# A change to a kernel

A Trainium2 kernel in raw Bass. Each change is traced through the code before it is run; then its result is given, and at the end why.

## The inputs

From the reference program:

~~~python
D_MODEL = 1024
BATCH = 1
SEQ = 512
DEPTH = 2
GRID_W = 64
CTX_LEN = 256
EPS = 1e-6
RET_HEADS = 8
RET_DV = D_MODEL // RET_HEADS
RET_DK = RET_DV // 2
RET_CHUNK = 128
ROPE_BASE = 10000.0
CONF_WIDTH = D_MODEL // 2
CONF_TAPS = 31
HY_WIDTH = D_MODEL // 2
HY_ORDER = 2
HY_SHORT_TAPS = 3
HY_BANDS = 16
HY_EMB = 2 * HY_BANDS + 1
HY_HIDDEN = 64
HY_DECAY_SHORT_PCT = 0.3
HY_DECAY_LONG_PCT = 1.5
HY_DECAY_TARGET = 1e-2
PEER_HEADS = 8
PEER_NKEYS = 128
PEER_EXPERTS = PEER_NKEYS * PEER_NKEYS
PEER_DKEY = D_MODEL // PEER_HEADS
PEER_TOPK = 16
PEER_TOKEN_BLOCK = 128
N_BRANCH = 3
OFF_Q = 0
OFF_K = OFF_Q + RET_HEADS * RET_DK
OFF_V = OFF_K + RET_HEADS * RET_DK
OFF_G = OFF_V + RET_HEADS * RET_DV
OFF_CONF = OFF_G + RET_HEADS * RET_DV
OFF_HY = OFF_CONF + 2 * CONF_WIDTH
OFF_GATE = OFF_HY + (HY_ORDER + 1) * HY_WIDTH
IN_COLS = OFF_GATE + N_BRANCH * D_MODEL
kernel_name = "hybrid_retention_conformer_hyena_peer_dit"
~~~

The reference program's inputs, by name, type and shape:

~~~text
x: float32 [1, 512, 1024]
c: float32 [1, 1024]
ctx: float32 [1, 256, 1024]
c_ctx: float32 [1024]
ada_w: float32 [2, 1024, 6144]
ada_b: float32 [2, 6144]
norm1_g: float32 [2, 1024]
norm2_g: float32 [2, 1024]
w_in: float32 [2, 1024, 8704]
ret_decay_logit: float32 [2, 2, 8]
ret_gn_g: float32 [2, 1024]
w_br_ret: float32 [2, 1024, 1024]
conf_dw_w: float32 [2, 31, 512]
conf_dw_b: float32 [2, 512]
conf_ln_g: float32 [2, 512]
conf_ln_b: float32 [2, 512]
w_br_conf: float32 [2, 512, 1024]
hy_short_w: float32 [2, 3, 1536]
hy_short_b: float32 [2, 1536]
hy_w1: float32 [2, 33, 64]
hy_b1: float32 [2, 64]
hy_freq: float32 [2, 64]
hy_w2: float32 [2, 64, 64]
hy_b2: float32 [2, 64]
hy_w3: float32 [2, 64, 2048]
hy_b3: float32 [2, 2048]
hy_bias: float32 [2, 2, 512]
w_br_hy: float32 [2, 512, 1024]
w_out: float32 [2, 1024, 1024]
peer_wq: float32 [2, 1024, 1024]
peer_keys: float32 [2, 8, 2, 128, 64]
peer_u: float32 [2, 16384, 1024]
peer_v: float32 [2, 16384, 1024]
final_g: float32 [1024]
~~~

## The kernel

This version passes the check below. Parts that the changes do not touch are left out, as marked.

~~~python
import math
from contextlib import ExitStack
import numpy as np
import concourse.bass as bass
from concourse import mybir
F32 = mybir.dt.float32
U32 = mybir.dt.uint32
F32R = mybir.dt.float32r
ALU = mybir.AluOpType
ACT = mybir.ActivationFunctionType
AX = mybir.AxisListType
ds = bass.ds
P = 128
D = 1024
KC = D // P
SEQ, CTX = 512, 256
DEPTH = 2
# ... lines 18 to 24 left out
NK = 128
TOPK = 16
NMIX, NQ = 92, 8
# ... lines 28 to 34 left out
NPAR = _at
class Count:
    def __init__(self, nc, stack, name):
        self.sem = stack.enter_context(nc.semaphore(name))
        self.base = 0
    def at(self, n):
# ... lines 41 to 47 stand in the diff
        M0 = -(-(14208 + NPAR + 265) // 8) * 8
        kept = stack.enter_context(nc.sbuf_tensor("kept", [P, M0], F32))
        sb_at = nc.sbuf_base - 4 * M0
# ... lines 51 to 57 stand in the diff
        blocks_done = new("blocks_done")
        bank_free = new("bank_free")
        gate_ready = new("gate_ready")
        consts_in = new("consts_loaded")
        store_done = new("store_done")
        pe_a, pe_b = new("pe_first"), new("pe_second")
        dve_a, dve_b, dve_c = new("dve_first"), new("dve_second"), new("dve_third")
        act_a, act_b = new("act_first"), new("act_second")
# ... lines 66 to 74 left out
        gates_in = [new("gates_loaded_0"), new("gates_loaded_1")]
        rows_in = [new(f"expert_rows_loaded_{k}") for k in range(6)]
        gate_stored = [new("gate_half_stored_0"), new("gate_half_stored_1")]
# ... lines 78 to 83 stand in the diff
        def area(at, *shape):
            n = int(np.prod(shape))
            v = flat(at, n)
            if len(shape) == 2:
                v = v.rearrange("p (a b) -> p a b", b=shape[1])
            if len(shape) == 3:
                v = v.rearrange("p (a b c) -> p a b c", b=shape[1], c=shape[2])
            return v
        T_OF = {"X": SEQ, "C": CTX}
# ... lines 93 to 98 left out
        ident, rotate, mean_d, mean_c, mean_h, ones, iota = (mats[:, n, :] for n in range(7))
# ... lines 100 to 111 left out
            a, n = PCOL[name]
            return pars[:, a:a + n]
# ... lines 114 to 124 stand in the diff
        place = [0]
        def v_block(l, i):
            return peer_uv[l * NK * P + i * P:l * NK * P + (i + 1) * P, D:2 * D]
        def block_of(entry):
            kind, l, n = entry
# ... lines 130 to 132 left out
        def load_ahead(eng, n):
            at, j = place[0] + 4, 0
            ahead = order[at:at + n]
            while j < len(ahead):
                kind, l, first = ahead[j]
# ... lines 138 to 140 left out
                if kind != "peer" and whole > 4:
                    with eng.Fori(0, whole // 4) as i:
                        for k in range(4):
                            eng.wait_ge(blocks_done.sem, blocks_done.at(4 * i + (j + k + 1)))
# ... lines 145 to 173 left out
        def act_round(act, x, hi):
            for kc in range(x.shape[1]):
                act.activation(hi[:, kc, :], x[:, kc, :], ACT.Copy).then_inc(act_a.sem, 1)
# ... lines 177 to 181 left out
        def act_round_block(act, hi2, j, n, k):
            act.wait_ge(loaded[k % 4].sem, loaded[k % 4].at(4 * j + (16 * (k // 4) + 16)))
            act.wait_ge(blocks_done.sem, blocks_done.at(j + (k - 1)))
            act.activation(hi2[:, k % 2, :], ring[:, k % 4, :], ACT.Copy).then_inc(block_hi.sem, 1)
        def dve_rest_block(dve, hi2, n, k):
# ... lines 187 to 196 stand in the diff
                        finish(i, k)
            for k in range(4):
# ... lines 199 to 201 left out
        def pe_split_linear(pe, hi2, first, n0, n, x, T):
            with pe.Fori(0, n // 4) as i:
                for k in range(4):
                    pe.wait_ge(block_lo.sem, block_lo.at(4 * i + (n0 + k + 1)))
                    pe.wait_ge(bank_free.sem, bank_free.at(4 * i + (first + k + 1)))
                    for kc in range(KC):
                        c = slice(kc * P, (kc + 1) * P)
# ... lines 209 to 214 stand in the diff
                for k in range(4):
                    sp.dma_start(ring[:, k, :], ada[0, k]).then_inc(loaded[k].sem, 16)
                sp.dma_start(res_flat["X"], xT).then_inc(consts_in.sem, 16)
                sp.dma_start(res_flat["C"], ctxT).then_inc(consts_in.sem, 16)
                sp.dma_start(mats.rearrange("p a b -> p (a b)"), k_mats).then_inc(consts_in.sem, 16)
                sp.dma_start(cs.rearrange("p a b -> p (a b)"), cT).then_inc(consts_in.sem, 16)
                sp.dma_start(fin_g, final_g).then_inc(consts_in.sem, 16)
                sp.wait_ge(consts_in.sem, consts_in.at(80))
            @block.scalar
            def _(act):
                act.wait_ge(consts_in.sem, consts_in.at(80))
                act.activation(cs_sig, cs, ACT.Sigmoid).then_inc(act_a.sem, 1)
            @block.vector
            def _(dve):
                dve.memset(eps, EPS)
                dve.memset(lt[:, 0, :], 0.0).then_inc(bank_free.sem, 4)
                dve.wait_ge(act_a.sem, act_a.at(1))
                dve.tensor_tensor(cs, cs, cs_sig, ALU.mult)
# ... lines 233 to 271 left out
                def _(sp):
                    load_ahead(sp, 48)
                @block.tensor
                def _(pe):
                    with pe.Fori(0, 4) as i:
                        pe_ada(pe, 3 * i)
                @block.scalar
                def _(act):
                    with act.Fori(0, 4) as i:
                        act_ada(act, 3 * i)
                @block.vector
                def _(dve):
                    dve_ada(dve)
# ... lines 285 to 288 left out
                def _(sp):
                    sp.dma_start(pars, par[l]).then_inc(consts_in.sem, 16)
                @block.scalar
                def _(act):
                    act.wait_ge(dve_a.sem, dve_a.at(1))
                    act.activation(lt[:, 1, :], lt[:, 0, :], ACT.Exp).then_inc(act_a.sem, 1)
# ... lines 295 to 478 left out
        def stage_norm(s, norm, dst, rs):
# ... lines 480 to 496 left out
                def _(pe):
                    for kc in range(KC):
                        pe.wait_ge(act_a.sem, act_a.at(kc + 1))
                        last = pe.matmul(ps[:, 7, 0:T], mean_d, dst[:, kc, :], start=kc == 0, stop=kc == KC - 1)
                    last.then_inc(pe_a.sem, 1)
                @block.vector
                def _(dve):
                    dve.wait_ge(root_ready.sem, root_ready.at(1))
                    dve.reciprocal(rs, rs)
                    dve.drain()
                    for kc in range(KC):
                        dve.tensor_tensor(dst[:, kc, :], res[s][:, kc, :], rs, ALU.mult).then_inc(dve_a.sem, 1)
# ... lines 509 to 512 left out
        def places(s):
# ... lines 514 to 533 left out
            m["branch_split"] = (split_tensor("hc_hi" + s, r + 2048, 4, T), split_tensor("hc_lo" + s, b + 20600, 4, T),
# ... lines 535 to 541 stand in the diff
            off = 0 if full else 4
# ... lines 543 to 552 stand in the diff
                    pe_split_linear(pe, hi2, 0, 0, n_qk, (u_hi, u_lo), T)
                    with pe.Fori(0, 2) as i:
                        for k in range(4):
                            pe.wait_ge(loaded[k].sem, loaded[k].at(16 * i + (4 * n_qk + 16)))
                            pe.wait_ge(bank_free.sem, bank_free.at(4 * i + (n_qk + k + 1)))
# ... lines 558 to 565 left out
                def _(act):
                    def rounder(first, n0):
                        return lambda j, k: act_round_block(act, hi2, j + first, n0, k)
                    def sigmoid(first):
                        def finish(i, k):
                            act.wait_ge(blocks_done.sem, blocks_done.at(4 * i + (first + k + 1)))
                            act.wait_ge(bank_free.sem, bank_free.at(4 * i + (first + k + 1)))
                            act.activation(tmp[:, k, :], ps[:, k, 0:T], ACT.Sigmoid).then_inc(gate_ready.sem, 1)
# ... lines 574 to 584 left out
                def _(dve):
                    def rest(n0):
                        return lambda j, k: dve_rest_block(dve, hi2, j + n0, k)
                    def keep_qk(i, k):
                        dve.wait_ge(blocks_done.sem, blocks_done.at(4 * i + (k + 1)))
                        dve.tensor_copy(qk[:, ds(4 * T * i + (off + k) * T, T)], ps[:, k, 0:T]).then_inc(bank_free.sem, 1)
                    def keep_v(i, k):
                        dve.wait_ge(blocks_done.sem, blocks_done.at(4 * i + (n_qk + k + 1)))
                        dve.tensor_copy(v[:, :, ds(4 * P * i + k * P, P)],
                                        ps[:, k, 0:T].rearrange("p (a b) -> p a b", b=P)).then_inc(bank_free.sem, 1)
                    def keep_g(i, k):
# ... lines 596 to 600 left out
                    def keep_glu(i, k):
                        if k % 2:
                            dve.wait_ge(gate_ready.sem, gate_ready.at(2 * i + (8 + (k + 1) // 2)))
                            dve.tensor_tensor(cp_flat[:, ds(2 * cstep * i + (k // 2) * cstep + HALF, T)],
# ... lines 605 to 625 stand in the diff
                        dve.tensor_copy(ctx_k, qk[:, 4 * T:8 * T].rearrange("p (a b) -> p a b", b=T))
# ... lines 627 to 632 stand in the diff
            block_lo.add(total - 8)
            streamed(total, total)
        def stage_rope(m):
# ... lines 636 to 638 left out
            with nc.Block() as block:
                @block.sync
                def _(sp):
                    sp.dma_start(cos, k_rope[0]).then_inc(consts_in.sem, 16)
                    sp.dma_start(sin, k_rope[1]).then_inc(consts_in.sem, 16)
                @block.tensor
                def _(pe):
                    for n in range(8):
                        if n >= 2:
                            pe.wait_ge(dve_a.sem, dve_a.at(n - 1))
                        pe.matmul(ps[:, n % 2, :], rotate, qk[:, n * 512:(n + 1) * 512], start=True, stop=True)\
                          .then_inc(pe_a.sem, 1)
                @block.vector
                def _(dve):
                    dve.wait_ge(consts_in.sem, consts_in.at(32))
                    for n in range(8):
                        x = qk[:, n * 512:(n + 1) * 512]
                        dve.wait_ge(pe_a.sem, pe_a.at(n + 1))
# ... lines 657 to 663 left out
        def stage_retention(s, m):
# ... lines 665 to 699 left out
            with nc.Block() as block:
                @block.sync
                def _(sp):
                    sp.dma_start(lag, k_dec).then_inc(consts_in.sem, 16)
                    sp.dma_start(decc.rearrange("p a b -> p (a b)"), k_decc).then_inc(consts_in.sem, 16)
                @block.scalar
                def _(act):
                    def exponentials(x, c):
                        act.wait_ge(exponents.sem, exponents.at(x + (c + 1)))
                        table = tables[c % 2]
# ... lines 710 to 735 left out
                def _(pe):
# ... lines 737 to 742 left out
                    def step(x, c):
# ... lines 744 to 747 left out
                        def score(j):
                            kind, jt = tiles[j]
# ... lines 750 to 769 left out
                def _(dve):
# ... lines 771 to 806 left out
                    def step(x, c):
                        if c % 2 == 0:
                            stage_pair(x, c)
                        table, table_c = tables[c % 2], tables_c[c % 2]
# ... lines 811 to 838 left out
        def stage_conformer(s, m):
# ... lines 840 to 854 left out
                def _(sp):
                    sp.dma_start(m["fwd"].rearrange("p a b c -> p (a b c)"), m["k_dft"][0]).then_inc(consts_in.sem, 16)
                    load_ahead(sp, 16)
# ... lines 858 to 949 left out
            act_a.add(2)
# ... lines 951 to 957 stand in the diff
            hs_flat = area(a, 12 * T)
# ... lines 959 to 962 left out
            fwd, k_dft = m["fwd"], m["k_dft"]
# ... lines 964 to 972 stand in the diff
                            sp.wait_ge(dve_a.sem, dve_a.at(1))
                        sp.dma_start(spec.rearrange("p k r c -> p (k r c)"), spec_d[SEG[s], o, :, 0:nt * 1024])\
# ... lines 975 to 985 stand in the diff
                            dve.tensor_tensor(y[:, k, 0, :], zr, spec[:, k, 0, :], ALU.mult)
# ... lines 987 to 990 left out
                            dve.tensor_tensor(y[:, k, 0, :], y[:, k, 0, :], tmp[:, 0, :], ALU.subtract)
# ... lines 992 to 1004 stand in the diff
                    with pe.Fori(0, 2) as o:
                        pe.wait_ge(dve_c.sem, dve_c.at(4 * o))
                        for n in range(nt):
                            for c in range(4):
                                last = pe.transpose(ps[:, n % 4, c * P:(c + 1) * P], z[:, c, n * P:(n + 1) * P], ident)
                            last.then_inc(pe_a.sem, 1)
# ... lines 1011 to 1021 left out
                        for c in range(4):
                            for k in range(nt):
                                for r in range(2):
                                    last = pe.matmul(ps[:, c, 0:T], y[:, k, r, c * P:(c + 1) * P], inv[:, k, r, :],
# ... lines 1026 to 1038 stand in the diff
            part = area(m["rest"] + 8192, 4, T)
# ... lines 1040 to 1046 stand in the diff
                @block.tensor
                def _(pe):
                    def merge_block(i, n):
                        k, c, kind = n % 4, n // 3, n % 3
# ... lines 1051 to 1074 left out
                def _(act):
                    def gate(i, n):
                        if n % 3 < 2:
                            c, kind = n // 3, n % 3
# ... lines 1079 to 1091 left out
                def _(dve):
# ... lines 1093 to 1106 left out
                    for i in range(2):
                        for n in range(12):
                            if 12 * i + n < 23:
# ... lines 1110 to 1115 stand in the diff
            block_hi.add(24)
            block_lo.add(24)
            streamed(24, 24)
        def stage_linear(s, x, split, evacuate):
            T = T_OF[s]
            x_hi, x_lo, hi2 = split
            with nc.Block() as block:
                @block.sync
                def _(sp):
                    load_ahead(sp, 8)
                @block.tensor
                def _(pe):
                    pe.wait_ge(dve_a.sem, dve_a.at(1))
                    pe_split_linear(pe, hi2, 0, 0, 8, (x_hi, x_lo), T)
                @block.scalar
                def _(act):
                    act_round(act, x, x_hi)
                    skewed(act, 8, lambda j, k: act_round_block(act, hi2, j, 0, k), lambda i, k: None, False, False)
                @block.vector
                def _(dve):
                    def keep(i, k):
                        dve.wait_ge(blocks_done.sem, blocks_done.at(4 * i + (k + 1)))
                        evacuate(dve, i, k).then_inc(bank_free.sem, 1)
                    dve_rest(dve, x, x_hi, x_lo, 0)
                    skewed(dve, 8, lambda j, k: dve_rest_block(dve, hi2, j, k), keep, False, False)
# ... lines 1141 to 1146 left out
        def stage_out(s, m):
            T = T_OF[s]
            def add(dve, i, k):
                x = res_flat[s][:, ds(4 * T * i + k * T, T)]
                gate = mod_flat[:, ds(8 * i + (2 * (16 + k) + SEG[s]), 1)]
                return dve.scalar_tensor_tensor(x, ps[:, k, 0:T], gate, x, ALU.mult, ALU.add)
# ... lines 1153 to 1166 stand in the diff
        gate_half = [area(M0 + 12288 + 8192 * h, NK, 64) for h in range(2)]
        qp = area(M0 + 28672, 8 * SEQ)
        keys_sb = area(M0 + 32768, 8, 256)
# ... lines 1170 to 1184 stand in the diff
            top_i = area(small + 1280, 8, 2, TOPK)
            top_u = top_i.bitcast(U32)
# ... lines 1187 to 1192 left out
            row_f = area(small + 2944, 128)
            total = area(small + 3328, 8)
            picked_t = area(small, 3, 128)
            at_i, at_j, weight = (picked_t[:, n, :] for n in range(3))
# ... lines 1197 to 1203 stand in the diff
            hot_i, hot_j = ([area(at + 512 * n, 4, NK) for at in (M0 + 4096, M0 + 5120, a + 5120)] for n in range(2))
            q3 = qp[:, 0:8 * T].rearrange("p (h t) -> p h t", t=T)
# ... lines 1206 to 1209 left out
            with nc.Block() as block:
                @block.sync
                def _(sp):
                    sp.dma_start(keys_sb.rearrange("p a b -> p (a b)"), keys[l]).then_inc(consts_in.sem, 16)
                    def store(t, half):
                        sp.wait_ge(act_b.sem, act_b.at(CHUNKS * t + 16 * half + 16))
                        sp.dma_start(gate_d[:, :, P * t + 64 * half:P * t + 64 * half + 64].rearrange("i p t -> p i t"),
                                     gate_half[half]).then_inc(gate_stored[half].sem, 16)
# ... lines 1218 to 1276 left out
                def _(act):
# ... lines 1278 to 1291 left out
                    def keep(t, n):
                        half, at = n // 16, 4 * (n % 16)
# ... lines 1294 to 1318 left out
                def _(dve):
# ... lines 1320 to 1425 left out
                    def weights(out):
                        return dve.tensor_tensor(out, best, total.unsqueeze(2).broadcast_to([P, 8, TOPK]), ALU.mult)
                    dve.memset(by_row[:, :, 4:7, 0:4], LOW)
                    for n in range(dense):
# ... lines 1430 to 1441 stand in the diff
            for c in gate_stored:
                c.add(16 * dense)
# ... lines 1444 to 1459 left out
        v_ring_hi = split_tensor("v_ring_hi", M0 + 12288, 2, 1024)
        w_hi = split_tensor("w_hi", M0 + 14336, 2, TD)
# ... lines 1462 to 1510 stand in the diff
            def walk(eng, step):
# ... lines 1512 to 1522 left out
            with nc.Block() as block:
# ... lines 1524 to 1552 left out
                def _(pool):
                    for q in range(NK * G):
                        if q >= NBUF:
                            pool.wait_ge(rows_free.sem, rows_free.at(q - NBUF + 1))
                        pool.indirect_dma_start(rows[q % NBUF], None, peer_uv,
                                                bass.IndirectOffsetOnAxis(ap=row_id[q % G][:, q // G:q // G + 1], axis=0))\
                            .then_inc(rows_in[q % NBUF].sem, 16)
# ... lines 1560 to 1613 left out
                def _(dve):
# ... lines 1615 to 1622 left out
                    def weigh(b, k):
                        if k % 2 == 0:
                            half = (k // 2) % 2
                            dve.wait_ge(gates_in[half].sem, gates_in[half].at(4 * b + 16))
# ... lines 1627 to 1635 left out
                    def row_of(k, g):
                        return (G * k + g) % NBUF
                    def dots(b, k):
                        for g in range(G):
# ... lines 1640 to 1646 stand in the diff
                        dve.wait_ge(gelu_ready.sem, gelu_ready.at(b + (k + 1)))
                        here = slice(G * k, G * k + G)
# ... lines 1649 to 1651 left out
                        for g in range(G):
                            dve.scalar_tensor_tensor(o_rows[g], rows[row_of(k, g)][:, D:2 * D], slot_w[:, G * k + g:G * k + g + 1],
                                                     o_rows[g], ALU.mult, ALU.add).then_inc(rows_free.sem, 1)
# ... lines 1655 to 1671 left out
            for g in gates_in:
                g.add(16 * NK // 4)
            for q in range(NBUF):
# ... lines 1675 to 1682 stand in the diff
                    for q in range(DENSE):
                        act.activation(dense_rows[q], ps[:, 2 * q:2 * q + 2, :].rearrange("p a b -> p (a b)"), ACT.Copy)\
                           .then_inc(act_a.sem, 1)
                @block.tensor
                def _(pe):
                    pe.wait_ge(act_a.sem, act_a.at(DENSE))
                    for n, (s, tiles) in enumerate(parts):
                        for kc in range(KC):
# ... lines 1691 to 1694 left out
                            last.then_inc(pe_a.sem, 1)
                @block.vector
                def _(dve):
                    for n, (s, tiles) in enumerate(parts):
                        for kc in range(KC):
                            dve.wait_ge(pe_a.sem, pe_a.at(KC * n + kc + 1))
                            x = res[s][:, kc, :]
                            dve.scalar_tensor_tensor(x, ps[:, kc, 0:T_OF[s]], mod[:, 40 + kc, SEG[s]:SEG[s] + 1], x,
                                                     ALU.mult, ALU.add).then_inc(dve_a.sem, 1)
# ... lines 1704 to 1717 stand in the diff
        stage_ada()
        for l in range(DEPTH):
            last = l == DEPTH - 1
            stage_modulation(l)
            if not last:
                stage_filters(l, "C")
# ... lines 1724 to 1735 stand in the diff
            @block.sync
            def _(sp):
                sp.dma_start(out, m["u"].rearrange("p a b -> p (a b)")).then_inc(store_done.sem, 16)
                sp.wait_ge(store_done.sem, store_done.at(16))
# ... lines 1740 to 1784 left out
def kernel(x, c, ctx, c_ctx, ada_w, ada_b, norm1_g, norm2_g, w_in, ret_decay_logit, ret_gn_g, w_br_ret, conf_dw_w,
# ... lines 1786 to 1789 left out
    A = np.asarray
    x, c, ctx, c_ctx, w_in = A(x), A(c), A(ctx), A(c_ctx), A(w_in)
    mix, par, keys = [], [], []
    for l in range(DEPTH):
# ... lines 1794 to 1812 left out
        parts = dict(n1=_chunks(norm1_g[l]), n2=_chunks(norm2_g[l]), ada_b=_chunks(ada_b[l]), gn=_chunks(ret_gn_g[l]),
                     cdw=cdw, cdb=_chunks(conf_dw_b[l]), clg=_chunks(conf_ln_g[l]), clb=_chunks(conf_ln_b[l]),
                     hsw=hsw, hsb=_chunks(hy_short_b[l]), hbias=hb, logit=logit, mlp=mlp)
        par.append(np.concatenate([parts[n] for n in _cols], 1))
# ... lines 1817 to 1821 left out
    arrays = {
        "xT": _tokens(x[0]), "cT": np.stack([_chunks(c[0]), _chunks(c_ctx)], 2).reshape(P, 16),
# ... lines 1824 to 1830 stand in the diff
        "k_feat_x": k["feat_x"], "k_feat_c": k["feat_c"], "k_win_x": k["win_x"], "k_win_c": k["win_c"],
# ... lines 1832 to 1838 left out
    build(nc, out=out, **args)
# ... lines 1840 to 1842 left out
~~~

## The check

Each version is built for the chip and then run in the instruction-level simulator with its race detector on. The run must end, and the outputs must be finite and agree with the reference within bounds. A version can fail by a data race, a semaphore race, a deadlock, NaN or inf, wrong values, a read of memory that it has not written, or a refusal by the build. The simulator fills memory that was never written with NaN and refuses most reads of bytes that still belong to an earlier tile. The race detector takes semaphore waits and drains, with what follows from them, as order. Queue order serves between TensorE's matmuls and transposes, except in the row-tile case below; on another engine it does not order a compute instruction's write after an earlier compute instruction's read, whatever the distance. It also counts as data races, when nothing orders them, two engines on one PSUM bank and 32-partition quadrant, reads included; two matmuls from different row tiles of one tiling mode into one bank and quadrant; and two Pool instructions in which different Q7 cores both read or both write the same 16 partitions, the cores being counted from each operand's start partition. A wait on an engine's compute instruction covers its earlier compute instructions. Most reads of SBUF or PSUM bytes last written under another tensor's name are refused, padding included.

## Change 1, to the kernel above

~~~diff
--- before.py
+++ after.py
@@ -41,7 +41,7 @@
         return n + self.base
     def add(self, n):
         self.base += n
-def build(nc, xT, cT, ctxT, final_g, ada, mix, peer_u, peer_uv, par, hw1, hw2, hw3, keys, k_mats, k_rope,
+def build(nc, xT, cT, ctxT, final_g, ada, mix, peer_u, peer_uv, peer_rows, peer_v, par, hw1, hw2, hw3, keys, k_mats, k_rope,
           k_dec, k_decc, k_feat_x, k_feat_c, k_win_x, k_win_c, k_dft_x, k_dft_c, out):
     stack = ExitStack()
     with stack:
@@ -51,7 +51,10 @@
         arena = stack.enter_context(nc.sbuf_tensor("arena", [P, 53200 - M0], F32))
         ps = stack.enter_context(nc.psum_tensor("psum", [P, 8, 512], F32))
         spec_d = nc.dram_tensor("spec_scratch", (2, 2, P, 4 * 2 * 512), F32, kind="Internal").ap()
-        gate_d = nc.dram_tensor("gate_scratch", (NK, P, SEQ + CTX), F32, kind="Internal").ap()
+        gate_d = nc.dram_tensor("gate_scratch", (NK, P, SEQ), F32, kind="Internal").ap()
+        ctx_rows_d = nc.dram_tensor("ctx_rows_scratch", (2, P, D), F32, kind="Internal").ap()
+        ctx_ids_d = nc.dram_tensor("ctx_ids_scratch", (2, P, P), U32, kind="Internal").ap()
+        ctx_gates_d = nc.dram_tensor("ctx_gates_scratch", (2, P, P), F32, kind="Internal").ap()
         def new(name):
             return Count(nc, stack, name)
         loaded = [new(f"weights_loaded_{k}") for k in range(4)]
@@ -78,6 +81,8 @@
         weighted, equal_ready = new("weighted_hots_ready"), new("equal_hots_ready")
         pe_c, turned = new("pe_third"), new("picks_turned")
         rows_free, dots_ready, gelu_ready = new("expert_rows_free"), new("dots_ready"), new("small_gelu_ready")
+        ctx_in, ctx_free, ctx_gelu = new("ctx_slots_loaded"), new("ctx_rows_free"), new("ctx_gelu_ready")
+        ctx_rows_in = [new(f"ctx_rows_loaded_{k}") for k in range(6)]
         a_ready, a_free, o_done = new("hidden_ready"), new("hidden_read"), new("outputs_done")
         def flat(at, n):
             return kept[:, at:at + n] if at < M0 else arena[:, at - M0:at - M0 + n]
@@ -114,11 +119,11 @@
         runs = []
         runs.append(("ada", 0, 0, 48))
         for l in range(DEPTH):
-            runs.append(("mix", l, 0, NMIX) if l == 0 else ("mix", l, 4, 12))
+            runs += [("mix", l, 0, NMIX), ("mix", l, NMIX, NQ)] if l == 0 else [("mix", l, 4, 12)]
             runs.append(("mix", l, 0, NMIX))
             runs.append(("mix", l, NMIX, NQ))
             if l < DEPTH - 1:
-                runs += [("ada", l + 1, 0, 48), ("mix", l, NMIX, NQ)]
+                runs.append(("ada", l + 1, 0, 48))
             runs.append(("peer", l, 0, 4))
         tables = {"ada": ada, "mix": mix}
         order = [(r, l, n + k) for r, l, n, m in runs for k in range(m)]
@@ -187,10 +192,15 @@
             dve.wait_ge(block_hi.sem, block_hi.at(n + (k + 1)))
             dve.tensor_tensor(ring_lo[:, k % 4, :], ring[:, k % 4, :], hi2[:, k % 2, :].bitcast(F32), ALU.subtract)\
                .then_inc(block_lo.sem, 1)
-        def skewed(eng, n, prepare, finish, begun, more):
+        def skewed(eng, n, prepare, finish, begun, more, unrolled=False):
             if not begun:
                 prepare(0, 0)
-            if n > 4:
+            if unrolled:
+                for i in range(n // 4 - 1):
+                    for k in range(4):
+                        prepare(4 * i, k + 1)
+                        finish(i, k)
+            elif n > 4:
                 with eng.Fori(0, n // 4 - 1) as i:
                     for k in range(4):
                         prepare(4 * i, k + 1)
@@ -209,6 +219,35 @@
                         last = pe_products(pe, ps[:, k, 0:T], (hi2[:, k % 2, c], ring_lo[:, k, c]),
                                            (x[0][:, kc, :], x[1][:, kc, :]), kc == 0, kc == KC - 1)
                     last.then_inc(blocks_done.sem, 1)
+        ctx_weight = area(M0 + 38312, P)
+        ctx_id = area(M0 + 38160, P).bitcast(U32)
+        ctx_gate = area(M0 + 38032, P)
+        ctx_h = area(M0 + 37008, D)
+        ctx_out = area(8192, D)
+        def gather_ctx(pool, table, bufs, first, end):
+            for q in range(end - first):
+                if q >= len(bufs):
+                    pool.wait_ge(ctx_free.sem, ctx_free.at(q - len(bufs) + 1))
+                pool.indirect_dma_start(bufs[q % len(bufs)], None, table,
+                                        bass.IndirectOffsetOnAxis(ap=ctx_id[:, first + q:first + q + 1], axis=0))\
+                    .then_inc(ctx_rows_in[q % len(bufs)].sem, 16)
+        def ctx_dots(dve, bufs, first, end):
+            for q in range(first, end):
+                k = q % len(bufs)
+                dve.wait_ge(ctx_rows_in[k].sem, ctx_rows_in[k].at(16 * (q // len(bufs) + 1)))
+                dve.tensor_tensor_reduce(bufs[k], bufs[k], ctx_h, 1.0, 0.0, ALU.mult, ALU.add, ctx_weight[:, q:q + 1])\
+                   .then_inc(ctx_free.sem, 1)
+        def ctx_adds(dve, bufs, start, first, end):
+            for q in range(first, end):
+                n = q - start
+                k = n % len(bufs)
+                dve.wait_ge(ctx_rows_in[k].sem, ctx_rows_in[k].at(16 * (n // len(bufs) + 1)))
+                dve.scalar_tensor_tensor(ctx_out, bufs[k], ctx_weight[:, q:q + 1], ctx_out, ALU.mult, ALU.add)\
+                   .then_inc(ctx_free.sem, 1)
+        def counted_ctx(bufs, n):
+            for k in range(len(bufs)):
+                ctx_rows_in[k].add(16 * len(range(k, n, len(bufs))))
+            ctx_free.add(n)
         with nc.Block() as block:
             @block.sync
             def _(sp):
@@ -535,7 +574,7 @@
                                  split_tensor("z_hi" + s, r + 4096, 4, T), split_tensor("z_lo" + s, b + 22648, 4, T))
             return m
         both = {s: places(s) for s in ("C", "X")}
-        def stage_project(s, m, full):
+        def stage_project(s, m, full, beside=False):
             T, nt = m["T"], m["nt"]
             n_qk = 8 if full else 4
             total = 44 if full else 12
@@ -543,10 +582,19 @@
             tmp = area(m["ret"], 4, T)
             qk, v, g = m["qk"], m["v"], m["g"]
             u_hi, u_lo, hi2 = m["project_split"]
+            bufs = [area(M0 + 20600 + 1024 * k, D) for k in range(6)]
             with nc.Block() as block:
                 @block.sync
                 def _(sp):
+                    if beside:
+                        sp.dma_start(ctx_id, ctx_ids_d[1]).then_inc(ctx_in.sem, 16)
+                        sp.dma_start(ctx_h, ctx_rows_d[1]).then_inc(ctx_in.sem, 16)
                     load_ahead(sp, total)
+                if beside:
+                    @block.gpsimd
+                    def _(pool):
+                        pool.wait_ge(ctx_in.sem, ctx_in.at(32))
+                        gather_ctx(pool, peer_rows, bufs, 0, P)
                 @block.tensor
                 def _(pe):
                     pe.wait_ge(dve_a.sem, dve_a.at(1))
@@ -605,21 +653,34 @@
                                               ps[:, k - 1, 0:T], tmp[:, k, :], ALU.mult).then_inc(bank_free.sem, 2)
                     hp_flat = m["hp"].rearrange("p a b -> p (a b)")
                     hstep = T + 2
+                    def with_dots(keep, first, each):
+                        def finish(i, k):
+                            keep(i, k)
+                            at = first + each * (4 * i + k)
+                            ctx_dots(dve, bufs, at, at + each)
+                        return finish if beside else keep
                     def keep_hp(i, k):
                         dve.wait_ge(blocks_done.sem, blocks_done.at(4 * i + (32 + k + 1)))
                         dve.tensor_copy(hp_flat[:, ds(4 * hstep * i + k * hstep + 1, T)], ps[:, k, 0:T]).then_inc(bank_free.sem, 1)
                     dve_rest(dve, m["u"], u_hi, u_lo, 0)
-                    skewed(dve, n_qk, rest(0), keep_qk, False, False)
-                    with dve.Fori(0, 2) as i:
-                        for k in range(4):
-                            keep_v(i, k)
+                    if beside:
+                        dve.wait_ge(ctx_in.sem, ctx_in.at(32))
+                    skewed(dve, n_qk, rest(0), with_dots(keep_qk, 0, 3), False, False, beside)
+                    if beside:
+                        for n in range(8):
+                            with_dots(keep_v, 24, 5)(n // 4, n % 4)
+                    else:
+                        with dve.Fori(0, 2) as i:
+                            for k in range(4):
+                                keep_v(i, k)
                     if full:
                         dve.memset(m["cp"][:, :, 0:HALF], 0.0)
                         dve.memset(m["cp"][:, :, HALF + T:], 0.0)
+                        skewed(dve, 8, rest(8), with_dots(keep_g, 64, 4), False, True, beside)
+                        skewed(dve, 8, rest(16), with_dots(keep_glu, 96, 4), True, True, beside)
+                        dve.drain()
                         dve.memset(m["hp"][:, :, 0:1], 0.0)
                         dve.memset(m["hp"][:, :, T + 1:], 0.0)
-                        skewed(dve, 8, rest(8), keep_g, False, True)
-                        skewed(dve, 8, rest(16), keep_glu, True, True)
                         skewed(dve, 12, rest(24), keep_hp, True, False)
                     if s == "C":
                         dve.drain()
@@ -627,6 +688,9 @@
                         dve.tensor_copy(ctx_v, v)
             if full:
                 gate_ready.add(12)
+            if beside:
+                ctx_in.add(32)
+                counted_ctx(bufs, P)
             act_a.add(KC)
             dve_a.add(1)
             block_hi.add(total - 8)
@@ -951,7 +1015,8 @@
             dve_a.add(3)
             gate_ready.add(8)
             streamed(16, 16)
-        def stage_hyena(s, m):
+        HYENA_ADDS = 54
+        def stage_hyena(s, m, beside=False):
             T, nt = m["T"], m["nt"]
             a = m["rest"]
             hs = area(a, 12, T)
@@ -964,9 +1029,21 @@
             inv = area(M0 + 12288, nt, 2, T)
             bias = par_of("hbias")
             z = hs[:, 0:4, :]
+            bufs = [area(6144, D), area(7168, D), area(M0 + 16384, D), area(M0 + 17408, D)]
             with nc.Block() as block:
+                if beside:
+                    @block.gpsimd
+                    def _(pool):
+                        pool.wait_ge(ctx_in.sem, ctx_in.at(32))
+                        gather_ctx(pool, peer_v, bufs, 0, HYENA_ADDS)
+                    @block.scalar
+                    def _(act):
+                        act.activation(ctx_weight, ctx_weight, ACT.Gelu_apprx_tanh).then_inc(ctx_gelu.sem, 1)
                 @block.sync
                 def _(sp):
+                    if beside:
+                        sp.dma_start(ctx_id, ctx_ids_d[1]).then_inc(ctx_in.sem, 16)
+                        sp.dma_start(ctx_gate, ctx_gates_d[1]).then_inc(ctx_in.sem, 16)
                     sp.dma_start(inv.rearrange("p a b c -> p (a b c)"), k_dft[1]).then_inc(consts_in.sem, 16)
                     for o in range(2):
                         if o == 1:
@@ -975,11 +1052,16 @@
                           .then_inc(gates_in[0].sem, 16)
                 @block.vector
                 def _(dve):
-                    with dve.Fori(0, 2) as o:
+                    def order_of(o):
+                        def adds(first, end):
+                            if beside:
+                                at = HYENA_ADDS // 2 * o
+                                ctx_adds(dve, bufs, 0, at + first, at + end)
                         for n in range(nt):
                             dve.wait_ge(pe_a.sem, pe_a.at(nt * o + (n + 1)))
                             dve.tensor_copy(ztm[:, n, :], ps[:, n % 4, :]).then_inc(dve_b.sem, 1)
                         dve.wait_ge(gates_in[0].sem, gates_in[0].at(16 * o + 16))
+                        adds(0, 4)
                         for k in range(nt):
                             dve.wait_ge(pe_b.sem, pe_b.at((nt + 4) * o + (k + 1)))
                             zr, zi = ps[:, 4 + 2 * (k % 2), :], ps[:, 5 + 2 * (k % 2), :]
@@ -992,13 +1074,29 @@
                             last = dve.tensor_tensor(y[:, k, 1, :], y[:, k, 1, :], tmp[:, 1, :], ALU.add)
                             last.then_inc(dve_b.sem, 1)
                             dve.drain()
+                            if k < 3:
+                                adds(4 + 2 * k, 6 + 2 * k)
                         dve.drain().then_inc(dve_a.sem, 1)
+                        adds(10, 15)
                         for c in range(4):
                             dve.wait_ge(pe_b.sem, pe_b.at((nt + 4) * o + (nt + c + 1)))
                             zc = z[:, c, :]
                             dve.scalar_tensor_tensor(zc, zc, bias[:, ds(4 * o + c, 1)], ps[:, c, 0:T], ALU.mult, ALU.add)
                             dve.drain()
                             dve.tensor_tensor(zc, zc, hs_flat[:, ds(4 * T * o + (4 + c) * T, T)], ALU.mult).then_inc(dve_c.sem, 1)
+                            if c < 3:
+                                adds(15 + 4 * c, 19 + 4 * c)
+                    if beside:
+                        dve.memset(ctx_out, 0.0)
+                        dve.wait_ge(ctx_in.sem, ctx_in.at(32))
+                        dve.wait_ge(ctx_gelu.sem, ctx_gelu.at(1))
+                        dve.tensor_tensor(ctx_weight, ctx_weight, ctx_gate, ALU.mult)
+                        dve.drain()
+                        order_of(0)
+                        order_of(1)
+                    else:
+                        with dve.Fori(0, 2) as o:
+                            order_of(o)
                 @block.tensor
                 def _(pe):
                     pe.wait_ge(consts_in.sem, consts_in.at(0))
@@ -1026,13 +1124,17 @@
                                                      start=k == r == 0, stop=(k, r) == (nt - 1, 1))
                             last.then_inc(pe_b.sem, 1)
             consts_in.add(16)
+            if beside:
+                ctx_in.add(32)
+                ctx_gelu.add(1)
+                counted_ctx(bufs, HYENA_ADDS)
             gates_in[0].add(32)
             pe_a.add(2 * nt)
             pe_b.add(2 * (nt + 4))
             dve_a.add(2)
             dve_b.add(4 * nt)
             dve_c.add(8)
-        def stage_merge_others(s, m):
+        def stage_merge_others(s, m, beside=False):
             T = m["T"]
             z = area(m["rest"], 12, T)[:, 0:4, :]
             tmp = area(m["rest"] + 6144, 4, T)
@@ -1040,7 +1142,12 @@
             mg = m["merged"].rearrange("p a t -> p (a t)")
             u_hi, u_lo, hi2 = m["merge_split"]
             hc_hi, hc_lo, z_hi, z_lo = m["branch_split"]
+            bufs = [area(6144, D), area(7168, D), area(M0 + 24696, D), area(M0 + 25720, D)]
             with nc.Block() as block:
+                if beside:
+                    @block.gpsimd
+                    def _(pool):
+                        gather_ctx(pool, peer_v, bufs, HYENA_ADDS, P)
                 @block.sync
                 def _(sp):
                     load_ahead(sp, 24)
@@ -1110,6 +1217,13 @@
                                 dve_rest_block(dve, hi2, 12 * i, n + 1)
                             if n % 3 == 2:
                                 merge(i, n // 3)
+                            if beside:
+                                at = HYENA_ADDS + 3 * (12 * i + n)
+                                ctx_adds(dve, bufs, HYENA_ADDS, at, at + 3)
+                    if beside:
+                        ctx_adds(dve, bufs, HYENA_ADDS, HYENA_ADDS + 72, P)
+            if beside:
+                counted_ctx(bufs, P - HYENA_ADDS)
             gate_ready.add(16)
             act_a.add(16)
             dve_a.add(3)
@@ -1153,14 +1267,15 @@
             stage_linear(s, m["merged"], m["merge_split"], add)
         def mixer(l, s):
             m = both[s]
+            beside = s == "X" and l < DEPTH - 1
             stage_norm(s, 0, m["u"], area(m["rest"], T_OF[s]))
-            stage_project(s, m, True)
+            stage_project(s, m, True, beside)
             if s == "X":
                 stage_rope(m)
             stage_retention(s, m)
             stage_conformer(s, m)
-            stage_hyena(s, m)
-            stage_merge_others(s, m)
+            stage_hyena(s, m, beside)
+            stage_merge_others(s, m, beside)
             stage_out(s, m)
         TOK = SEQ + CTX
         ht = {"X": area(M0, KC, SEQ), "C": area(M0 + 4096, KC, CTX)}
@@ -1170,15 +1285,19 @@
         small = M0 + 34816
         DENSE = 3
         TD = DENSE * P
-        GATHERED = {0: [("X", 3), ("C", 0), ("C", 1)], 1: [("X", 3)]}
-        row_id = [area(7808 + 128 * g, P).bitcast(U32) for g in range(3)]
+        GATHERED = {0: [("X", 3), ("C", 0)], 1: [("X", 3)]}
+        row_id = [area(7808 + 128 * g, P).bitcast(U32) for g in range(2)]
+        gate_in = area(M0 + 38144, P)
+        ctx_ids = [area(M0 + 128 * t, P).bitcast(U32) for t in range(2)]
+        ctx_gates = [area(M0 + 256 + 128 * t, P) for t in range(2)]
+        ctx_turned = area(M0 + 1024, 2, D)
         def slot_gate(l):
             g = len(GATHERED[l])
-            return area(8192, P, g)
+            return area(M0 + 37888, P, g)
         def stage_select(l, s, with_ada):
             T = T_OF[s]
             dense = DENSE if s == "X" else 0
-            gathered = [t for v, t in GATHERED[l] if v == s]
+            gathered = [3] if s == "X" else [0, 1]
             nt = dense + len(gathered)
             CHUNKS = 32
             top = area(small + 1024, 8, 2, TOPK)
@@ -1197,7 +1316,7 @@
             a = M0 + 6144
             PAIRS = 7 * TOPK
             by_row = area(a + 4096, 8, PAIRS).rearrange("p h (r c) -> p h r c", c=TOPK)
-            swapped, shift = area(small + 3456, 128), area(small + 2944, 128)
+            swapped, shift = area(small + 384, 128), area(small + 2944, 128)
             sc, sc2, cand = area(a, 8, 2, NK), area(a + 2048, 8, 2, NK), area(a + 4096, 8, PAIRS)
             cand2 = area(a, 8, PAIRS)
             match = area(a + 2048, 8, TOPK, TOPK)
@@ -1430,12 +1549,13 @@
                         pick(n)
                         weights(picked[:, 2, :].rearrange("p (h k) -> p h k", k=TOPK)).then_inc(dve_a.sem, 1)
                     for n in range(dense, nt):
-                        g = GATHERED[l].index((s, gathered[n - dense]))
+                        t = gathered[n - dense]
                         pick(n)
-                        weights(slot_gate(l)[:, :, g].rearrange("p (h k) -> p h k", k=TOPK))
+                        gate_to = slot_gate(l)[:, :, 0] if s == "X" else ctx_gates[t]
+                        weights(gate_to.rearrange("p (h k) -> p h k", k=TOPK))
                         dve.scalar_tensor_tensor(row_f, picked[:, 0, :], float(NK), picked[:, 1, :], ALU.mult, ALU.add)
                         dve.drain()
-                        dve.tensor_scalar(row_id[g], row_f, float(l * NK * P), None, ALU.add)
+                        dve.tensor_scalar(row_id[0] if s == "X" else ctx_ids[t], row_f, float(l * NK * P), None, ALU.add)
                     if with_ada:
                         dve_ada(dve)
             consts_in.add(16)
@@ -1462,49 +1582,86 @@
         w_lo = split_tensor("w_lo", M0 + 15104, 2, TD)
         w = area(M0 + 15872, 2, TD)
         gt = area(M0 + 16640, 2, 2, TD)
-        h_rows = [area(M0 + 18176 + 1024 * g, D) for g in range(3)]
-        o_rows = [area(M0 + 21248 + 1024 * g, D) for g in range(3)]
-        junk = [area(M0 + at, D) for at in (24320, 26112, 27136)]
+        h_rows = [area(M0 + 18176 + 1024 * g, D) for g in range(2)]
+        o_rows = [area(M0 + 21248 + 1024 * g, D) for g in range(2)]
         slot_a, slot_g, slot_w = (area(M0 + 25344 + 16 * n, 16) for n in range(3))
         zeros = area(M0 + 25472, 512)
         rows = [area(M0 + 2048 * q, 2 * D) for q in range(6)]
         dense_rows = [area(M0 + 1024 * q, D) for q in range(DENSE)]
         query_split = {s: (split_tensor("q_hi" + s, M0 + 6144, KC, T_OF[s]), split_tensor("q_lo" + s, at, KC, T_OF[s]),
                            split_tensor("q_ring_hi" + s, M0 + 10240, 2, 1024)) for s, at in (("X", M0 + 12288), ("C", M0 + 8192))}
+        def stage_park():
+            x = ht["C"]
+            with nc.Block() as block:
+                @block.tensor
+                def _(pe):
+                    for t in range(2):
+                        for kc in range(KC):
+                            last = pe.transpose(ps[:, 2 * t + kc // 4, (kc % 4) * P:(kc % 4 + 1) * P], x[:, kc, P * t:P * t + P], ident)
+                        last.then_inc(pe_a.sem, 1)
+                @block.scalar
+                def _(act):
+                    for t in range(2):
+                        act.wait_ge(pe_a.sem, pe_a.at(t + 1))
+                        act.activation(ctx_turned[:, t, :], ps[:, 2 * t:2 * t + 2, :].rearrange("p a b -> p (a b)"), ACT.Copy)\
+                           .then_inc(act_a.sem, 1)
+                @block.sync
+                def _(sp):
+                    for t in range(2):
+                        sp.dma_start(ctx_ids_d[t], ctx_ids[t]).then_inc(store_done.sem, 16)
+                        sp.dma_start(ctx_gates_d[t], ctx_gates[t]).then_inc(store_done.sem, 16)
+                    for t in range(2):
+                        sp.wait_ge(act_a.sem, act_a.at(t + 1))
+                        sp.dma_start(ctx_rows_d[t], ctx_turned[:, t, :]).then_inc(store_done.sem, 16)
+                    sp.wait_ge(store_done.sem, store_done.at(96))
+            pe_a.add(2)
+            act_a.add(2)
+            store_done.add(96)
         def stage_split(l):
-            gathered = GATHERED[l]
+            two = len(GATHERED[l]) == 2
             with nc.Block() as block:
+                if two:
+                    @block.sync
+                    def _(sp):
+                        sp.dma_start(row_id[1], ctx_ids_d[0]).then_inc(ctx_in.sem, 16)
+                        sp.dma_start(gate_in, ctx_gates_d[0]).then_inc(ctx_in.sem, 16)
+                        for half in range(2):
+                            sp.wait_ge(gate_stored[half].sem, gate_stored[half].at(0))
+                        sp.dma_start(h_rows[1], ctx_rows_d[0]).then_inc(ctx_in.sem, 16)
+                        sp.wait_ge(ctx_in.sem, ctx_in.at(48))
                 @block.scalar
                 def _(act):
                     for kc in range(KC):
                         act.activation(h_hi[:, kc, :], ht["X"][:, kc, 0:TD], ACT.Copy).then_inc(act_a.sem, 1)
                     for half in range(2):
                         act.wait_ge(gate_stored[half].sem, gate_stored[half].at(0))
-                    for g in range(len(gathered)):
-                        act.wait_ge(pe_a.sem, pe_a.at(g + 1))
-                        act.activation(h_rows[g], ps[:, 2 * g:2 * g + 2, :].rearrange("p a b -> p (a b)"), ACT.Copy)
+                    act.wait_ge(pe_a.sem, pe_a.at(1))
+                    act.activation(h_rows[0], ps[:, 0:2, :].rearrange("p a b -> p (a b)"), ACT.Copy)
                 @block.tensor
                 def _(pe):
-                    for g, (s, t) in enumerate(gathered):
-                        for kc in range(KC):
-                            last = pe.transpose(ps[:, 2 * g + kc // 4, (kc % 4) * P:(kc % 4 + 1) * P],
-                                                ht[s][:, kc, P * t:P * t + P], ident)
-                        last.then_inc(pe_a.sem, 1)
+                    for kc in range(KC):
+                        last = pe.transpose(ps[:, kc // 4, (kc % 4) * P:(kc % 4 + 1) * P], ht["X"][:, kc, TD:SEQ], ident)
+                    last.then_inc(pe_a.sem, 1)
                 @block.vector
                 def _(dve):
                     for half in range(2):
                         dve.wait_ge(gate_stored[half].sem, gate_stored[half].at(0))
                     dve.memset(zeros, 0.0)
-                    for g in range(len(gathered)):
+                    for g in range(len(GATHERED[l])):
                         dve.memset(o_rows[g], 0.0)
+                    if two:
+                        dve.wait_ge(ctx_in.sem, ctx_in.at(48))
+                        dve.tensor_copy(slot_gate(l)[:, :, 1], gate_in)
                     for kc in range(KC):
                         dve.wait_ge(act_a.sem, act_a.at(kc + 1))
                         dve.tensor_tensor(h_lo[:, kc, :], ht["X"][:, kc, 0:TD], h_hi[:, kc, :].bitcast(F32), ALU.subtract)
             act_a.add(KC)
-            pe_a.add(len(gathered))
+            pe_a.add(1)
+            if two:
+                ctx_in.add(48)
         def stage_experts(l):
             G = len(GATHERED[l])
-            NBUF = 6 if G == 3 else 4
+            NBUF = 4
             PER = 4
             gates = slot_gate(l)
             kinds = order[place[0] + 4:place[0] + 8]
@@ -1640,7 +1797,7 @@
                             sem = rows_in[row_of(k, g)]
                             turn = 16 * ((G * k + g) // NBUF) + 16
                             dve.wait_ge(sem.sem, sem.at((16 * G // NBUF) * b + turn))
-                            last = dve.tensor_tensor_reduce(junk[g], rows[row_of(k, g)][:, 0:D], h_rows[g], 1.0, 0.0, ALU.mult, ALU.add,
+                            last = dve.tensor_tensor_reduce(rows[row_of(k, g)][:, 0:D], rows[row_of(k, g)][:, 0:D], h_rows[g], 1.0, 0.0, ALU.mult, ALU.add,
                                                             slot_a[:, G * k + g:G * k + g + 1])
                         last.then_inc(dots_ready.sem, 1)
                     def add_rows(b, k):
@@ -1675,8 +1832,9 @@
                 rows_in[q].add(16 * NK * G // NBUF)
             rows_free.add(NK * G)
         def stage_merge_experts(l):
-            parts = [(s, [o_rows[GATHERED[l].index((s, t))] if (s, t) in GATHERED[l] else dense_rows[t]
-                          for t in range(T_OF[s] // P)]) for s in (("X", "C") if l < DEPTH - 1 else ("X",))]
+            parts = [("X", dense_rows + o_rows[0:1])]
+            if l < DEPTH - 1:
+                parts.append(("C", [o_rows[1], ctx_out]))
             with nc.Block() as block:
                 @block.scalar
                 def _(act):
@@ -1704,14 +1862,14 @@
             act_a.add(DENSE)
             pe_a.add(KC * len(parts))
             dve_a.add(KC * len(parts))
-        def peer(l, segs):
-            for s in segs:
-                x = ht[s]
-                stage_norm(s, 1, x, area(small, T_OF[s]))
-                def keep(dve, i, k, T=T_OF[s]):
-                    return dve.tensor_copy(qp[:, ds(4 * T * i + k * T, T)], ps[:, k, 0:T])
-                stage_linear(s, x, query_split[s], keep)
-                stage_select(l, s, l < DEPTH - 1 and s == "X")
+        def choose(l, s):
+            stage_norm(s, 1, ht[s], area(small, T_OF[s]))
+            def keep(dve, i, k):
+                T = T_OF[s]
+                return dve.tensor_copy(qp[:, ds(4 * T * i + k * T, T)], ps[:, k, 0:T])
+            stage_linear(s, ht[s], query_split[s], keep)
+            stage_select(l, s, l < DEPTH - 1 and s == "X")
+        def experts(l):
             stage_split(l)
             stage_experts(l)
             stage_merge_experts(l)
@@ -1724,12 +1882,15 @@
             stage_filters(l, "X")
             if not last:
                 mixer(l, "C")
+                choose(l, "C")
+                stage_park()
             else:
                 m = both["C"]
                 stage_norm("C", 0, m["u"], area(m["rest"], CTX))
                 stage_project("C", m, False)
             mixer(l, "X")
-            peer(l, ("X",) if last else ("X", "C"))
+            choose(l, "X")
+            experts(l)
         m = both["X"]
         stage_norm("X", 2, m["u"], area(m["rest"], SEQ))
         with nc.Block() as block:
@@ -1824,7 +1985,8 @@
         "ctxT": _tokens(ctx[0]), "final_g": _chunks(final_g),
         "ada": np.stack([_blocks(ada_w[l]) for l in range(DEPTH)]), "mix": np.stack(mix),
         "peer_u": A(peer_u).reshape(DEPTH, NK, P, KC, P).transpose(0, 1, 4, 3, 2).reshape(DEPTH, NK, P, D),
-        "peer_uv": np.concatenate([A(peer_u), A(peer_v)], 2).reshape(DEPTH * NK * P, 2 * D), "par": np.stack(par),
+        "peer_uv": np.concatenate([A(peer_u), A(peer_v)], 2).reshape(DEPTH * NK * P, 2 * D),
+        "peer_rows": A(peer_u).reshape(DEPTH * NK * P, D), "peer_v": A(peer_v).reshape(DEPTH * NK * P, D), "par": np.stack(par),
         "hw1": A(hy_w1), "hw2": A(hy_w2),
         "hw3": np.concatenate([A(hy_w3), A(hy_b3)[:, None, :]], 1), "keys": np.stack(keys),
         "k_mats": k["mats"], "k_rope": k["rope"], "k_dec": k["dec"], "k_decc": k["decc"],
~~~

### Trace

1. Hunks in order.
- `build` gains `peer_rows` and `peer_v`. `gate_d` shrinks to SEQ columns, and `ctx_rows_d`, `ctx_ids_d` and `ctx_gates_d` are new.
- New counts: `ctx_in`, `ctx_free`, `ctx_gelu` and six `ctx_rows_in`.
- `runs`: the context query blocks move ahead of the second mixer pass.
- `skewed` gets an unrolled form.
- New areas `ctx_weight`, `ctx_id`, `ctx_gate`, `ctx_h`, `ctx_out`, with helpers `gather_ctx`, `ctx_dots`, `ctx_adds`, `counted_ctx`.
- `stage_project`: gathers and 128 dots beside it; the hp edge memsets move later behind a drain.
- `stage_hyena`: GELU, gate product and 54 adds; `stage_merge_others`: 74 adds.
- `stage_select`: new places for `swapped`, `slot_gate`, ids and gates.
- New `stage_park`; `stage_split`, `stage_experts` (NBUF 4, in-place dots) and `stage_merge_experts` altered; `peer` split into `choose` and `experts`; two host arrays.

2. Weight order. Does `runs` match the calls? For l = 0 the calls are mixer C (92 blocks), choose C (8), mixer X (92), choose X (8, then 48 ada blocks in the select) and experts. The list gives mix 92, query 8, mix 92, query 8, ada 48, peer 4. For l = 1 it gives 12, 92, 8, peer, as called. The two agree.

3. Space. `ctx_weight` ends at M0 + 38440 and the arena holds 53200 - M0 words, so M0 must be at most 14760, which means NPAR at most 287. The lines that set NPAR are left out. The visible columns (8 + 8 + 48 + 8 for norms, ada and gn, 124 conv taps, 12 for its bias and norm, 36 + 12 + 8 for hyena) make about 256 before `logit` and `mlp`. That leaves room for about 31 more columns, so a fit is plausible but not provable from the printed lines.

4. Parking. `ctx_ids` take M0 to M0 + 256, `ctx_gates` M0 + 256 to M0 + 512, and `ctx_turned` M0 + 1024 to M0 + 3072. `ht["C"]` starts at M0 + 4096, so no visible overlap exists. PE raises `pe_a` once per t, ACT waits for t + 1 and raises `act_a`, and SP waits for that before each row store. Six stores of 16 make 96, and `store_done.at(96)` waits for all of them before the block ends.

5. Gather in project. `pool.wait_ge(ctx_in.sem, ctx_in.at(32))` needs both loads complete, so sharing one semaphore is sound. Trips q = 0 to 5 go freely. Trip 6 waits for `ctx_free` 1, which dot 0 raises. Dot 6 waits for `ctx_rows_in[0]` at 32. Trip 127 uses slot 1 and waits for 122 dots. Each slot has at most one transfer in flight, so each count is unambiguous. The bookkeeping adds 16 times 22 for slots 0 and 1, and 16 times 21 for the others, which sums to 128 rows.

6. Dots. `keep_qk` covers 8 times 3 = 24, `keep_v` 8 times 5 up to 64, `keep_g` 8 times 4 up to 96, and `keep_glu` 8 times 4 up to 128. Each dot reads `bufs[k]` and `ctx_h` and writes `bufs[k]` in place, element for element, plus its own column of `ctx_weight`. Adjacent dots share only the read-only `ctx_h`. Neither hazard nor deadlock shows: every dot's row depends only on earlier dots. The hp edge memsets come after the last dot and a `dve.drain()`, which covers the in-place writes if hp shares those bytes.

7. Hyena set-up. ACT rewrites `ctx_weight` and raises `ctx_gelu`. DVE zeroes `ctx_out`, waits for `ctx_in` and `ctx_gelu`, multiplies by `ctx_gate`, and executes `dve.drain()` before the first add. Memset to first add and product to scalar read are therefore ordered. The add ranges are 0-4, 4-10, 10-15 and 15-27 per order, 54 in all. Merge takes 24 times 3 = 72 and then 126 to 128.

8. The adds themselves. The line is `dve.scalar_tensor_tensor(ctx_out, bufs[k], ctx_weight[:, q:q + 1], ctx_out, ALU.mult, ALU.add)`. Every trip reads and writes the same 1024 words of `ctx_out`. What orders add 1 after add 0? Between them stands only `dve.wait_ge(ctx_rows_in[k].sem, ...)` with k = 1. That semaphore is raised by gather 1, which had no `ctx_free` wait, since q < 4. It therefore says nothing of add 0. Adds 2 and 3 stand the same way.

9. Does the ring supply the order later? Gather 4 waits for `ctx_free.at(1)`, so add 4 follows add 0, with add 3 still unordered against it. In general add q is ordered after add q - 4, never after add q - 1. A mid-run trip, q = 16 in `adds(15, 19)`, needs gather 16, which needs 13 completed adds; add 15 is not among them. The last two adds in merge, 126 and 127, depend on adds 122 and 123 only.

10. Could DVE queue order serve? The Trainium skill's VectorE page says that the pipeline flush does not make a same-engine read after write safe, and that a semaphore or an intervening op removes the stale read. The check names waits and drains as order, and queue order only for TensorE. The hyena code here puts `dve.drain()` between `scalar_tensor_tensor(zc, ...)` and the product that reads `zc`; nothing of that kind stands inside `ctx_adds`. The drains in `order_of` separate groups of adds, not the members of one group.

11. Remaining places. In `stage_experts` the in-place dots write columns 0 to D while `add_rows` reads D to 2D, which are disjoint. `ctx_out` at 8192 lies clear of `row_id`, now 7808 to 8064. `stage_split` waits for three loads totalling 48 before copying `gate_in`. Whether `swapped` at `small + 384` and `slot_gate` at `small + 3072` meet hidden areas cannot be settled, since lines 1187 to 1192 are left out.

12. Weighing. The certain fault on the printed lines is the chain of accumulations into `ctx_out` with no drain or covering wait between neighbours, present from adds 0 and 1 in hyena of layer 0 on every schedule. The hidden overlaps and the NPAR limit are only possible. The forecast is that the race detector reports a data race on `ctx_out` between consecutive VectorE instructions.

Verdict before the run: it fails with a data race (chance of passing: 17 in 100).

### Result

The version failed with a data race.

~~~text
RaceCondition: Single-core race (core 0)
READ(kept) without proper synchronization with prior op WRITE(kept) which is DVE instruction #1579, but this READ is only synchronized with DVE instructions through #1574.
Prior Instruction I-8830 : DVE TensorScalarPtr wait:S[ctx_rows_loaded_0]>=368 out=[dt.float32@kept_set+8192:[[14760, 128], [1, 1024]]] in=[dt.float32@kept_set+6144:[[14760, 128], [1, 1024]], dt.float32@arena_set+38312:[[38440, 128], [1, 1]], dt.float32@kept_set+8192:[[14760, 128], [1, 1024]]] op0=AluOpType.mult reverse0=False op1=AluOpType.add reverse1=False apply_transpose=False is_tensor_scalar_addr=False is_scalar_tensor_tensor=True is_tensor_tensor_scan=False negate_second_output=False  update:S[ctx_rows_free]++1
Current Instruction I-8832 : DVE TensorScalarPtr wait:S[ctx_rows_loaded_1]>=368 out=[dt.float32@kept_set+8192:[[14760, 128], [1, 1024]]] in=[dt.float32@kept_set+7168:[[14760, 128], [1, 1024]], dt.float32@arena_set+38313:[[38440, 128], [1, 1]], dt.float32@kept_set+8192:[[14760, 128], [1, 1024]]] op0=AluOpType.mult reverse0=False op1=AluOpType.add reverse1=False apply_transpose=False is_tensor_scalar_addr=False is_scalar_tensor_tensor=True is_tensor_tensor_scan=False negate_second_output=False  update:S[ctx_rows_free]++1
~~~

## Trying a fix

Step 8 found it: the prior instruction, #1579, is add 0 (6144, weight 38312); the current one is add 1 (7168, 38313). Both read and write `kept` at 8192, `ctx_out`. Each 368 is the project's 352 plus 16. `ctx_adds` needs a drain before every accumulation.

~~~diff
--- before.py
+++ after.py
@@ -243,4 +243,5 @@
                 k = n % len(bufs)
                 dve.wait_ge(ctx_rows_in[k].sem, ctx_rows_in[k].at(16 * (n // len(bufs) + 1)))
+                dve.drain()
                 dve.scalar_tensor_tensor(ctx_out, bufs[k], ctx_weight[:, q:q + 1], ctx_out, ALU.mult, ALU.add)\
                    .then_inc(ctx_free.sem, 1)
~~~

A drain before each add orders it after the previous one, in hyena, in merge and across the groups. `ctx_free` is still raised once per add, so no count, wait or area changes. The run stopped in layer 0's hyena, so a fault in merge, split or experts may still be hidden, for example an overlap with a left-out area. The visible counts and places agree, which favours a pass. Chance of passing: 77 in 100.

The patched version passed the check.

The pass confirms that the unordered adds were the fault and that no second one lay behind it in the check; the patched version was not run on a chip. The drain cures it. "Needs a drain before every accumulation" is too wide: add 4 of each order in `stage_hyena`, for one, already follows the `dve.drain()` of the k loop. Such drains are spare. The printed lines show no other place to mend.

## Why change 1 failed

The rule comes from the check: on VectorE queue order does not count, while waits and drains do. Before the change these lines had no `ctx_out` to protect.

For a chip, the Trainium skill's VectorE page says the automatic flush does not make a same-engine read after write safe. Its stale cases were a [P,1] scalar operand and the tail of a tile just written. The adds here instead stream 1024 words at the same offsets, so whether a chip would go wrong on them is unclear.

The trace in hindsight. The trace's forecast was right. Step 8 decided it, and step 10 supplied the rule.

Step 3's "about 256" is false: its own terms sum to 264, leaving 23 columns, not "about 31". It rested on left-out lines; the message's row sizes, 14760 and 38440, close it, since `ctx_weight` ends exactly at 38440.

Step 9's "with add 3 still unordered against it" is false: the `dve.drain()` in the k loop body lies between `adds(0, 4)` and `adds(4, 6)`. Its "never after add q - 1" fails there too, as step 10's remark on groups implies.

Step 11's doubt about `swapped` and `slot_gate` is settled in the simulator by the patched version, which keeps both places and passes.

To carry over. When a change accumulates into one SBUF tensor by successive VectorE instructions, check that each add is ordered after the previous add by a drain or a wait that covers it; a wait on the arrival of the next input row covers only the adds its gather had to wait for.
